# A change to a kernel

A Trainium2 kernel in Tile. Each change is traced through the code before it is run; then its result is given, and at the end why.

## The inputs

From the reference program:

~~~python
D_MODEL = 1024
BATCH = 1
SEQ = 1024
DEPTH = 1
DEC_BATCH = 8
DEC_SEQ = 1
PAST_LEN = 8192
PAGE_SIZE = 128
CONF_CH = D_MODEL // 2
CONF_KW = 31
N_HEADS = 4
HEAD_K = 128
HEAD_V = 128
QK_DIM = N_HEADS * HEAD_K
V_DIM = N_HEADS * HEAD_V
QKV_DIM = 2 * QK_DIM + V_DIM
SHORT_KW = 4
CHUNK = 64
D_FF = -(-(8 * D_MODEL) // (3 * 256)) * 256
RMS_EPS = 1e-6
LN_EPS = 1e-5
O_GLU_A = CONF_CH
O_GLU_B = 2 * CONF_CH
O_QKV = O_GLU_B + QKV_DIM
O_Z = O_QKV + V_DIM
O_BETA = O_Z + N_HEADS
O_ALPHA = O_BETA + N_HEADS
O_MERGE_A = O_ALPHA + D_MODEL
IN_DIM = O_MERGE_A + D_MODEL
kernel_name = "hybrid_conformer_gdn_adaln_step"
_first_inputs = setup_inputs
_narrow_inputs = setup_inputs
~~~

The reference program's inputs, by name, type and shape:

~~~text
x_prompt: float32 [1, 1024, 1024]
x_sample: float32 [8, 1, 1024]
c_prompt: float32 [1, 1024]
c_sample: float32 [8, 1024]
state_conformer_conv: float32 [1, 8, 30, 512]
state_short_conv: float32 [1, 8, 3, 1536]
state_delta: float32 [1, 8, 4, 128, 128]
w_ada: float32 [1, 1024, 6144]
b_ada: float32 [1, 6144]
norm1_g: float32 [1, 1024]
w_in: float32 [1, 1024, 5128]
conf_dw_w: float32 [1, 31, 512]
conf_dw_b: float32 [1, 512]
conf_ln_g: float32 [1, 512]
conf_ln_b: float32 [1, 512]
w_conf_out: float32 [1, 512, 1024]
short_conv_w: float32 [1, 4, 1536]
a_log: float32 [1, 4]
dt_bias: float32 [1, 4]
delta_norm_g: float32 [1, 128]
w_delta_out: float32 [1, 512, 1024]
w_merge_out: float32 [1, 1024, 1024]
norm2_g: float32 [1, 1024]
w_ffn_in: float32 [1, 1024, 5632]
w_ffn_out: float32 [1, 2816, 1024]
final_norm_g: float32 [1024]
~~~

## The kernel

This version passes the check below.

~~~python
from contextlib import ExitStack
import numpy as np
import concourse.bass as bass
import concourse.tile as tile
from concourse import mybir
from concourse._compat import with_exitstack
from concourse.masks import make_identity
F32 = mybir.dt.float32
F32R = mybir.dt.float32r
AF = mybir.ActivationFunctionType
ALU = mybir.AluOpType
AX = mybir.AxisListType
PSUM = bass.MemoryType.PSUM
DRAM = bass.MemoryType.DRAM
P = 128
NP = 1024
NS = 8
T = NP + NS
NCH = T // 3
KD = 8
NH = 4
NCK = 8
KW = 31
SW = 4
NF = 22
RMS_EPS = 1e-6
LN_EPS = 1e-5
FGROUPS = (6, 6, 5, 5)
NHALF = 8
_PAR = [("g1", 8), ("g2", 8), ("gf", 8), ("bada", 48), ("cdw", 4 * KW), ("cdb", 4),
        ("clg", 4), ("clb", 4), ("scw", 12 * SW), ("dng", 1), ("alog", 4), ("dtb", 4)]
POFF = {}
_o = 0
for _n, _w in _PAR:
    POFF[_n] = (_o, _w)
    _o += _w
NPAR = _o
GLU_A, GLU_B, QT0, KT0, VT0, ZT0, MA0, MB0 = 0, 4, 8, 12, 16, 20, 24, 32
@with_exitstack
def trunk_step(ctx, tc, I, O):
    nc = tc.nc
    V, A, G, PE, SP = nc.vector, nc.scalar, nc.gpsimd, nc.tensor, nc.sync
    cst = ctx.enter_context(tc.tile_pool(name="cst", bufs=1))
    hp = ctx.enter_context(tc.tile_pool(name="hp", bufs=16))
    dp = ctx.enter_context(tc.tile_pool(name="dp", bufs=14))
    fp = ctx.enter_context(tc.tile_pool(name="fp", bufs=6))
    up_ = ctx.enter_context(tc.tile_pool(name="up", bufs=2))
    wp = ctx.enter_context(tc.tile_pool(name="wp", bufs=2))
    tp = ctx.enter_context(tc.tile_pool(name="tp", bufs=NHALF))
    cp = ctx.enter_context(tc.tile_pool(name="cp", bufs=3))
    sm = ctx.enter_context(tc.tile_pool(name="sm", bufs=2))
    pp = ctx.enter_context(tc.tile_pool(name="pp", bufs=8, space=PSUM))
    dr = ctx.enter_context(tc.tile_pool(name="dr", bufs=1, space=DRAM))
    def slot_h(name, dt=F32):
        return hp.tile([P, T], dt, tag="h", name=name)
    def slot(name, dt=F32):
        return dp.tile([P, T], dt, tag="d", name=name)
    def slot_f(name, dt=F32):
        return fp.tile([P, T], dt, tag="f", name=name)
    def slot_u(name, dt=F32):
        return up_.tile([P, NP + 30], dt, tag="u", name=name)
    def bank(name):
        return pp.tile([P, 512], F32, tag="ps", name=name)
    def half(name):
        return tp.tile([P, 512], F32, tag="t", name=name)
    def chunk(name):
        return cp.tile([P, NCH], F32, tag="c", name=name)
    ident = cst.tile([P, P], F32, name="ident")
    make_identity(nc, ident)
    ones = cst.tile([P, 32], F32, name="ones")
    V.memset(ones, 1.0)
    sel = cst.tile([P, P], F32, name="sel")
    V.memset(sel, 0.0)
    for g in range(4):
        V.memset(sel[32 * g:32 * g + 1, :], 1.0)
    eps6 = cst.tile([P, 1], F32, name="eps6")
    V.memset(eps6, RMS_EPS)
    eps5 = cst.tile([P, 1], F32, name="eps5")
    V.memset(eps5, LN_EPS)
    par = cst.tile([P, NPAR], F32, name="par")
    cT = cst.tile([P, KD, 32], F32, name="cT")
    SP.dma_start(cT, I["cT"])
    A.activation(cT, cT, AF.Silu)
    def pr(name, i, n=1):
        o = POFF[name][0]
        return par[:, o + i:o + i + n]
    mods = cst.tile([P, 6, KD, 9], F32, name="mods")
    SH1, SC1, GT1, SH2, SC2, GT2 = range(6)
    def split(dst_hi, dst_lo, src):
        A.activation(dst_hi, src, AF.Copy)
        G.tensor_tensor(dst_lo, src, dst_hi.bitcast(F32), ALU.subtract)
    def vsplit(dst_hi, dst_lo, src):
        A.activation(dst_hi, src, AF.Copy)
        V.tensor_tensor(dst_lo, src, dst_hi.bitcast(F32), ALU.subtract)
    def weights(src, n):
        raw = wp.tile([P, 1024], F32, tag="raw", name="raw", bufs=1)
        SP.dma_start(raw[:, :n], src)
        hi = wp.tile([P, 1024], F32R, tag="hi", name="whi")
        lo = wp.tile([P, 1024], F32R, tag="lo", name="wlo")
        split(hi[:, :n], lo[:, :n], raw[:, :n])
        return hi, lo
    def passes(w, xs, k, off):
        hi, lo = w
        s = slice(off + k * P, off + k * P + P)
        return ((hi[:, s], xs[k][0]), (hi[:, s], xs[k][1]), (lo[:, s], xs[k][0]))
    def product(w, xs, nk, n, off=0, name="mm"):
        ps = bank(name)
        i, last = 0, 3 * nk - 1
        for k in range(nk):
            for l, r in passes(w, xs, k, off):
                PE.matmul(ps[:, :NCH], l, r[:, n * NCH:(n + 1) * NCH], start=i == 0, stop=i == last)
                i += 1
        return ps
    def rows_sum(srcs, c0, c1):
        w4 = (c1 - c0) // 4
        ps = bank("rs")
        for i, s in enumerate(srcs):
            for g in range(4):
                PE.matmul(ps[32 * g:32 * g + 32, :w4], ones, s[:, c0 + g * w4:c0 + (g + 1) * w4],
                          start=i == 0, stop=i == len(srcs) - 1)
        return ps, w4
    def rows_bcast(dst, rows, c0, w4):
        for g in range(4):
            ps = bank("rb")
            PE.matmul(ps[:, :w4], sel[32 * g:32 * g + 32, :], rows[32 * g:32 * g + 32, :w4],
                      start=True, stop=True)
            A.activation(dst[:, c0 + g * w4:c0 + (g + 1) * w4], ps[:, :w4], AF.Copy)
    def rstd(dst, srcs, c0, c1, n, eps):
        ps, w4 = rows_sum(srcs, c0, c1)
        r = half("rr")
        A.activation(r[:, :w4], ps[:, :w4], AF.Sqrt, scale=1.0 / n, bias=eps)
        V.reciprocal(r[:, :w4], r[:, :w4])
        rows_bcast(dst, r, c0, w4)
    def ada_out(ps, n, dsts):
        rw = half("adr")
        A.activation(rw[:, :n], ps[:, :n], AF.Copy)
        for j in range(n // P):
            pt = bank("adt")
            PE.transpose(pt[:, :P], rw[:, j * P:(j + 1) * P], ident)
            for g in range(4):
                mod, kt = dsts[g][j]
                V.tensor_scalar(mods[:, mod, kt, :], pt[:, 32 * g:32 * g + 9],
                                pr("bada", mod * KD + kt), None, ALU.add)
    def ada_round(srcs, n, dsts, pool_tile):
        ps = bank("ada")
        per = 1024 // (4 * n)
        for d in range(KD // per):
            raw = pool_tile()
            SP.dma_start(raw[:, :1024], srcs[d])
            for kk in range(per):
                k = d * per + kk
                for g in range(4):
                    c = kk * 4 * n + g * n
                    PE.matmul(ps[32 * g:32 * g + 32, :n], cT[:, k, :], raw[:, c:c + n],
                              start=k == 0, stop=k == KD - 1)
        ada_out(ps, n, dsts)
    x = [slot(f"x{k}") for k in range(KD)]
    for k in range(KD):
        SP.dma_start(x[k], I["x"][:, k, :])
    SP.dma_start(par, I["par"])
    sq = []
    for k in range(KD):
        s = slot_f("sq")
        A.activation(s, x[k], AF.Square)
        sq.append(s)
    rb = slot("rb1")
    rstd(rb, sq, 0, T, 1024.0, eps6)
    a1 = cst.tile([P, KD, 9], F32, name="a1")
    hs = [(slot_h(f"hh{k}", F32R), slot_h(f"hl{k}", F32R)) for k in range(KD)]
    def modulate(xk, r, a_, sh, hi, lo, tmp, c0, c1):
        p1 = min(c1, NP)
        V.scalar_tensor_tensor(tmp[:, c0:p1], xk[:, c0:p1], a_[:, 0:1], r[:, c0:p1], ALU.mult, ALU.mult)
        if c1 > NP:
            s = slice(NP, T)
            V.tensor_tensor(tmp[:, s], xk[:, s], r[:, s], ALU.mult)
            V.tensor_tensor(tmp[:, s], tmp[:, s], a_[:, 1:9], ALU.mult)
            V.tensor_tensor(tmp[:, s], tmp[:, s], sh[:, 1:9], ALU.add)
        A.activation(tmp[:, c0:p1], tmp[:, c0:p1], AF.Identity, bias=sh[:, 0:1])
        A.activation(hi[:, c0:c1], tmp[:, c0:c1], AF.Copy)
        V.tensor_tensor(lo[:, c0:c1], tmp[:, c0:c1], hi[:, c0:c1].bitcast(F32), ALU.subtract)
    for j in range(4):
        ada_round([I["wada1"][j, d] for d in range(4)], P,
                  [[(SC1, 2 * j)], [(SH1, 2 * j)], [(SC1, 2 * j + 1)], [(SH1, 2 * j + 1)]],
                  lambda: slot("adw"))
        for k in (2 * j, 2 * j + 1):
            V.tensor_scalar(a1[:, k, :], mods[:, SC1, k, :], 1.0, pr("g1", k), ALU.add, ALU.mult)
            modulate(x[k], rb, a1[:, k, :], mods[:, SH1, k, :], hs[k][0], hs[k][1], slot_f("ht"), 0, T)
    hb, lb = weights(I["wba"], KD * 8)
    ba_ps = [bank("ba") for _ in range(3)]
    w0 = weights(I["win"][KT0], 1024)
    k0_ps = [bank("k0") for _ in range(3)]
    for k in range(KD):
        for n in range(3):
            for i, (l, r) in enumerate(((hb, 0), (hb, 1), (lb, 0))):
                PE.matmul(ba_ps[n][:8, :NCH], l[:, k * 8:k * 8 + 8], hs[k][r][:, n * NCH:(n + 1) * NCH],
                          start=k == 0 and i == 0, stop=k == KD - 1 and i == 2)
        for n in range(3):
            for i, (l, r) in enumerate(passes(w0, hs, k, 0)):
                PE.matmul(k0_ps[n][:, :NCH], l, r[:, n * NCH:(n + 1) * NCH],
                          start=k == 0 and i == 0, stop=k == KD - 1 and i == 2)
    ba = slot_f("ba")
    for n in range(3):
        A.activation(ba[:8, n * NCH:(n + 1) * NCH], ba_ps[n][:8, :NCH], AF.Copy)
    bat = cst.tile([P, 8, 9], F32, name="bat")
    V.memset(bat, 0.0)
    bps = bank("bat")
    for c in range(NCK):
        PE.transpose(bps[:, c * 8:c * 8 + 8], ba[:8, c * P:(c + 1) * P], ident[:8, :8])
    PE.transpose(bps[:8, 64:72], ba[:8, NP:T], ident[:8, :8])
    V.tensor_copy(bat[:, :, 0:8], bps[:, 0:64].rearrange("p (c e) -> p e c", e=8))
    V.tensor_copy(bat[:8, :, 8], bps[:8, 64:72])
    gt = half("gates")
    triu = gt[:, 0:P]
    V.memset(triu, 1.0)
    G.affine_select(triu, triu, [[1, P]], ALU.is_ge, 0.0, base=0, channel_multiplier=-1)
    ax, eg_, den, z_, z2_, ser = (gt[:, P + 36 * i:P + 36 * i + 36].rearrange("p (h c) -> p h c", h=NH)
                                  for i in range(6))
    beta = cst.tile([P, NH, 9], F32, name="beta")
    A.activation(beta, bat[:, 0:4, :], AF.Sigmoid)
    def bc9(ap):
        return ap.unsqueeze(2).to_broadcast([P, NH, 9])
    V.tensor_tensor(ax, bat[:, 4:8, :], bc9(pr("dtb", 0, 4)), ALU.add)
    V.tensor_scalar(eg_, ax, -1.0, None, ALU.mult)
    V.tensor_tensor(eg_, eg_, ax, ALU.min)
    A.activation(eg_, eg_, AF.Exp)
    V.tensor_scalar(den, eg_, 2.0, None, ALU.add)
    V.reciprocal(den, den)
    V.tensor_tensor(z_, eg_, den, ALU.mult)
    V.tensor_tensor(z2_, z_, z_, ALU.mult)
    V.tensor_scalar(ser, z2_, 2.0 / 17, 2.0 / 15, ALU.mult, ALU.add)
    for d in (13, 11, 9, 7, 5, 3, 1):
        V.tensor_tensor(ser, ser, z2_, ALU.mult)
        V.tensor_scalar(ser, ser, 2.0 / d, None, ALU.add)
    V.tensor_tensor(ser, ser, z_, ALU.mult)
    V.scalar_tensor_tensor(ser, ax, 0.0, ser, ALU.max, ALU.add)
    nea = cst.tile([P, NH], F32, name="nea")
    A.activation(nea, pr("alog", 0, 4), AF.Exp)
    V.tensor_scalar(nea, nea, -1.0, None, ALU.mult)
    gg = cst.tile([P, 32], F32, name="gg")
    V.tensor_tensor(gg.rearrange("p (h c) -> p h c", h=NH), ser[:, :, 0:8],
                    nea.unsqueeze(2).to_broadcast([P, NH, 8]), ALU.mult)
    bg = cst.tile([P, NH, 2], F32, name="bg")
    V.tensor_copy(bg[:, :, 0], beta[:, :, 8])
    V.tensor_tensor(bg[:, :, 1], ser[:, :, 8], nea, ALU.mult)
    gps = bank("gc")
    PE.matmul(gps[:32, :P], gg, triu, start=True, stop=True)
    gch = half("gcT")
    gcT = gch[:32, :P]
    V.tensor_copy(gcT, gps[:32, :P])
    gcd = dr.tile([32, P], F32, name="gcd")
    SP.dma_start(gcd, gcT)
    gps2 = bank("gct")
    PE.transpose(gps2[:, :32], gcT, ident[:32, :32])
    gct = cst.tile([P, 32], F32, name="gct")
    V.tensor_copy(gct, gps2[:, :32])
    glast = cst.tile([P, 32], F32, name="glast")
    SP.dma_start(glast, gcd[:, P - 1:P].rearrange("c o -> o c").partition_broadcast(P))
    egc = cst.tile([P, 32], F32, name="egc")
    A.activation(egc, gct, AF.Exp)
    negc = cst.tile([P, 32], F32, name="negc")
    V.tensor_scalar(negc, egc, -1.0, None, ALU.mult)
    kde = cst.tile([P, 32], F32, name="kde")
    V.tensor_tensor(kde, glast, gct, ALU.subtract)
    A.activation(kde, kde, AF.Exp)
    egl = cst.tile([P, 32], F32, name="egl")
    A.activation(egl, glast, AF.Exp)
    xs4 = cst.tile([P, 12, NS, SW], F32, name="xs4")
    SP.dma_start(xs4[:, :, :, 0:3], I["sshort"])
    nsp = cst.tile([P, 12, 3], F32, name="nsp")
    def qkv_tile(mt, ps3=None):
        i = mt - QT0
        w = None if ps3 else weights(I["win"][mt], 1024)
        R = slot_f("R")
        V.memset(R[:, 0:3], 0.0)
        for n in range(3):
            ps = ps3[n] if ps3 else product(w, hs, KD, n)
            e = NCH if n < 2 else NCH - NS
            A.activation(R[:, 3 + n * NCH:3 + n * NCH + e], ps[:, :e], AF.Copy)
            if n == 2:
                V.tensor_copy(xs4[:, i, :, 3], ps[:, e:NCH])
        V.tensor_copy(nsp[:, i, :], R[:, NP:NP + 3])
        acc = slot("cv")
        V.tensor_scalar(acc[:, :NP], R[:, 0:NP], pr("scw", i * SW), None, ALU.mult)
        for t in range(1, SW):
            V.scalar_tensor_tensor(acc[:, :NP], R[:, t:t + NP], pr("scw", i * SW + t), acc[:, :NP],
                                   ALU.mult, ALU.add)
        A.activation(acc[:, :NP], acc[:, :NP], AF.Silu)
        return acc
    sk, rq, rqe, wj = (cst.tile([P, 32], F32, name=n_) for n_ in ("sk", "rq", "rqe", "wj"))
    ss = cst.tile([P, NH, 2, 8], F32, name="ss")
    pd = dr.tile([P, NCK, 3, NH * P], F32, name="pd")
    md, xd, ud = (dr.tile([4, NH, NCK, 32, 32], F32, name=n_) for n_ in ("md", "xd", "ud"))
    kT, M = [], []
    def diag(t_, r, cols):
        return t_[r, :NP].rearrange("p (c i) -> p c i", c=NCK)[:, :, cols]
    def blk(t_, c4):
        return t_[:, c4:c4 + 4].unsqueeze(2).to_broadcast([P, 4, P])
    def c4v(ap):
        return ap.rearrange("p (c e) -> p c e", c=4)
    for h in range(NH):
        kh = qkv_tile(KT0 + h, k0_ps if h == 0 else None)
        qh = qkv_tile(QT0 + h)
        vh = qkv_tile(VT0 + h)
        kT.append(kh)
        nps = bank("ns")
        for i, s in enumerate((kh, qh)):
            t_ = slot_f("nsq")
            A.activation(t_[:, :NP], s[:, :NP], AF.Square)
            for g in range(4):
                PE.matmul(nps[32 * g:32 * g + 32, i * 256:(i + 1) * 256], ones, t_[:, g * 256:(g + 1) * 256],
                          start=True, stop=True)
        rw = half("nr")
        A.activation(rw, nps, AF.Copy)
        ntp = bank("nt")
        for i in range(4):
            PE.transpose(ntp[:, i * P:(i + 1) * P], rw[:, i * P:(i + 1) * P], ident)
        V.tensor_copy(ss[:, h].rearrange("p i (g f) -> p i f g", f=2),
                      ntp.rearrange("p (i f g e) -> p i f g e", i=2, f=2, g=4)[:, :, :, :, 0])
        hc = slice(8 * h, 8 * h + 8)
        A.activation(sk[:, hc], ss[:, h, 0, :], AF.Sqrt, bias=eps6)
        A.activation(rq[:, hc], ss[:, h, 1, :], AF.Sqrt, bias=eps6)
        V.reciprocal(rq[:, hc], rq[:, hc])
        V.tensor_scalar(rq[:, hc], rq[:, hc], float(P) ** -0.5, None, ALU.mult)
        V.tensor_tensor(rqe[:, hc], rq[:, hc], egc[:, hc], ALU.mult)
        V.tensor_scalar(wj[:, hc], ss[:, h, 0, :], RMS_EPS, None, ALU.add)
        V.reciprocal(wj[:, hc], wj[:, hc])
        V.tensor_tensor(wj[:, hc], wj[:, hc], beta[:, h, 0:8], ALU.mult)
        Mh = slot(f"M{h}")
        M.append(Mh)
        SP.dma_start(pd[:, :, 0, h * P:(h + 1) * P], qh[:, :NP].rearrange("p (c e) -> p c e", c=NCK))
        for hf in range(2):
            c0 = 8 * h + 4 * hf
            em = half("em")
            SP.dma_start(em, gcd[c0:c0 + 4, :].rearrange("c t -> (c t)").partition_broadcast(P))
            V.tensor_tensor(c4v(em), c4v(em), blk(gct, c0), ALU.subtract)
            G.affine_select(c4v(em), c4v(em), [[0, 4], [1, P]], ALU.is_ge, -1.0e4, base=0,
                            channel_multiplier=-1)
            A.activation(em, em, AF.Exp)
            mp, qp, vp = bank("mp"), bank("qp"), bank("vp")
            for c in range(4):
                cs = slice((4 * hf + c) * P, (4 * hf + c + 1) * P)
                b_ = slice(c * P, (c + 1) * P)
                PE.matmul(mp[:, b_], kh[:, cs], kh[:, cs], start=True, stop=True)
                PE.matmul(qp[:, b_], kh[:, cs], qh[:, cs], start=True, stop=True)
            for c in range(4):
                cs = slice((4 * hf + c) * P, (4 * hf + c + 1) * P)
                PE.transpose(vp[:, c * P:(c + 1) * P], vh[:, cs], ident)
            pt_ = half("pt")
            V.tensor_tensor(pt_, qp, em, ALU.mult)
            SP.dma_start(pd[:, 4 * hf:4 * hf + 4, 1, h * P:(h + 1) * P], c4v(pt_))
            for c in range(4):
                cs = slice((4 * hf + c) * P, (4 * hf + c + 1) * P)
                b_ = slice(c * P, (c + 1) * P)
                V.scalar_tensor_tensor(Mh[:, cs], mp[:, b_], wj[:, c0 + c:c0 + c + 1], em[:, b_],
                                       ALU.mult, ALU.mult)
                A.activation(vh[:, cs], vp[:, b_], AF.Copy, scale=sk[:, c0 + c:c0 + c + 1])
        SP.dma_start(pd[:, :, 2, h * P:(h + 1) * P], vh[:, :NP].rearrange("p (c e) -> p c e", c=NCK))
        for a in range(4):
            r = slice(32 * a, 32 * a + 32)
            SP.dma_start(md[a, h].rearrange("c p i -> p c i"), diag(Mh, r, r))
    D, X, Tm = slot("D"), slot("X"), slot("Xt")
    SP.dma_start(D[:, :1024], md.rearrange("a h c p i -> (a h c) (p i)"))
    V.memset(X[:, :1024], 0.0)
    X3 = X[:, :1024].rearrange("p (i e) -> p i e", i=32)
    D3 = D[:, :1024].rearrange("p (j i) -> p j i", j=32)
    V.memset(X[:, 0:1024:33], 1.0)
    T3 = Tm[:, :1024].rearrange("p (i e) -> p i e", i=32)
    for j in range(31):
        n = 31 - j
        V.tensor_tensor(T3[:, :n, :j + 1], D3[:, j, j + 1:].unsqueeze(2).to_broadcast([P, n, j + 1]),
                        X3[:, j, :j + 1].unsqueeze(1).to_broadcast([P, n, j + 1]), ALU.mult)
        V.tensor_tensor(X3[:, j + 1:, :j + 1], X3[:, j + 1:, :j + 1], T3[:, :n, :j + 1], ALU.subtract)
    V.tensor_copy(T3, X3.rearrange("p i e -> p e i"))
    TT = []
    for h in range(NH):
        t_ = slot(f"TT{h}")
        V.memset(t_[:, :NP], 0.0)
        TT.append(t_)
    flat = "a h c p i -> (a h c) (p i)"
    SP.dma_start(xd.rearrange(flat), X[:, :1024])
    SP.dma_start(ud.rearrange(flat), Tm[:, :1024])
    for h in range(NH):
        for a in range(4):
            r = slice(32 * a, 32 * a + 32)
            for dst, src in ((M[h], xd), (TT[h], ud)):
                SP.dma_start(diag(dst, r, r), src[a, h].rearrange("c p i -> p c i"))
    for h in range(NH):
        for b in range(2):
            r0, r1 = slice(64 * b, 64 * b + 32), slice(64 * b + 32, 64 * b + 64)
            wps = bank("w32")
            for c in range(NCK):
                o = c * P
                PE.matmul(wps[r1, c * 32:c * 32 + 32], M[h][r0, o + r1.start:o + r1.stop],
                          M[h][r0, o + r0.start:o + r0.stop], start=True, stop=True)
            W = half("W32")
            A.activation(W[r1, :256], wps[r1, :256], AF.Copy)
            zqs = bank("z32")
            for c in range(NCK):
                o = c * P
                PE.matmul(zqs[r0, c * 32:c * 32 + 32], W[r1, c * 32:c * 32 + 32],
                          TT[h][r1, o + r1.start:o + r1.stop], start=True, stop=True)
            A.activation(diag(TT[h], r0, r1), zqs[r0, :256].rearrange("p (c i) -> p c i", c=NCK), AF.Copy,
                         scale=-1.0)
            if b == 0:
                zps = bank("y32")
                for c in range(NCK):
                    o = c * P
                    PE.matmul(zps[r1, c * 32:c * 32 + 32], TT[h][r1, o + r1.start:o + r1.stop],
                              W[r1, c * 32:c * 32 + 32], start=True, stop=True)
                A.activation(diag(M[h], r1, r0), zps[r1, :256].rearrange("p (c i) -> p c i", c=NCK), AF.Copy,
                             scale=-1.0)
                V.memset(diag(M[h], r0, r1), 0.0)
    s0, s1 = slice(0, 64), slice(64, 128)
    for h in range(NH):
        wps = bank("w64")
        for c in range(NCK):
            o = c * P
            PE.matmul(wps[s1, c * 64:c * 64 + 64], M[h][s0, o + 64:o + 128], M[h][s0, o:o + 64],
                      start=True, stop=True)
        W = half("W64")
        A.activation(W[s1, :], wps[s1, :], AF.Copy)
        zqs = bank("y64")
        for c in range(NCK):
            o = c * P
            PE.matmul(zqs[s0, c * 64:c * 64 + 64], W[s1, c * 64:c * 64 + 64], TT[h][s1, o + 64:o + 128],
                      start=True, stop=True)
        A.activation(diag(TT[h], s0, s1), zqs[s0, :].rearrange("p (c i) -> p c i", c=NCK), AF.Copy, scale=-1.0)
    S = cst.tile([P, 512], F32, name="S")
    oss = cst.tile([P, 32], F32, name="oss")
    ov = M
    oss3 = oss.rearrange("p (h c) -> p h c", h=NH)
    def h4(ap):
        return ap.rearrange("p (h e) -> p h e", h=NH)
    for c in range(NCK):
        cs = slice(c * P, (c + 1) * P)
        def col(t_, h):
            return t_[:, 8 * h + c:8 * h + c + 1]
        qc, pc, vc = half("qc"), half("pc"), half("vc")
        for i, t_ in enumerate((qc, pc, vc)):
            if i or c:
                SP.dma_start(t_, pd[:, c, i, :])
        kp = bank("kp")
        for h in range(NH):
            PE.transpose(kp[:, h * P:(h + 1) * P], kT[h][:, cs], ident)
        kd = half("kd")
        V.tensor_tensor(h4(kd), h4(kp), kde[:, c:32:8].unsqueeze(2).to_broadcast([P, NH, P]), ALU.mult)
        if c:
            ks = bank("ks")
            for h in range(NH):
                e = slice(h * P, (h + 1) * P)
                PE.matmul(ks[:, e], kT[h][:, cs], S[:, e], start=True, stop=True)
                V.scalar_tensor_tensor(vc[:, e], ks[:, e], col(negc, h), vc[:, e], ALU.mult, ALU.add)
            qs = bank("qs")
            t1 = half("t1")
            for h in range(NH):
                e = slice(h * P, (h + 1) * P)
                PE.matmul(qs[:, e], qc[:, e], S[:, e], start=True, stop=True)
                A.activation(t1[:, e], qs[:, e], AF.Copy, scale=col(rqe, h))
        ty = bank("ty")
        vh = half("vh")
        for h in range(NH):
            e = slice(h * P, (h + 1) * P)
            PE.matmul(ty[:, e], TT[h][:, cs], vc[:, e], start=True, stop=True)
            A.activation(vh[:, e], ty[:, e], AF.Copy, scale=col(wj, h))
        ds_ = bank("ds")
        for h in range(NH):
            e = slice(h * P, (h + 1) * P)
            PE.matmul(ds_[:, e], kd[:, e], vh[:, e], start=True, stop=True)
            if c:
                V.scalar_tensor_tensor(S[:, e], S[:, e], col(egl, h), ds_[:, e], ALU.mult, ALU.add)
            else:
                V.tensor_copy(S[:, e], ds_[:, e])
        po = bank("po")
        for h in range(NH):
            e = slice(h * P, (h + 1) * P)
            end_pe = PE.matmul(po[:, e], pc[:, e], vh[:, e], start=True, stop=True)
            if c:
                V.scalar_tensor_tensor(ov[h][:, cs], po[:, e], col(rq, h), t1[:, e], ALU.mult, ALU.add)
            else:
                V.tensor_scalar(ov[h][:, cs], po[:, e], col(rq, h), None, ALU.mult)
        osq = half("osq")
        for h in range(NH):
            e = slice(h * P, (h + 1) * P)
            A.activation(osq[:, e], ov[h][:, cs], AF.Square)
        end_v = V.tensor_reduce(oss3[:, :, c], h4(osq), AX.X, ALU.add)
    end_sp = SP.dma_start(O["ndp"], S)
    SP.dma_start(O["nsp"], nsp)
    us = slot_f("us")[:, :4 * NS * KW].rearrange("p (m b t) -> p m b t", m=4, b=NS)
    SP.dma_start(us[:, :, :, 0:KW - 1], I["sconf"])
    ca = []
    for m in range(4):
        wb = weights(I["win"][GLU_B + m], 1024)
        sgm = [chunk("sgm") for _ in range(3)]
        for n in range(3):
            ps = product(wb, hs, KD, n)
            A.activation(sgm[n], ps[:, :NCH], AF.Sigmoid)
        wa = weights(I["win"][GLU_A + m], 1024)
        u = slot_u("u")
        V.memset(u[:, 0:30], 0.0)
        for n in range(3):
            ps = product(wa, hs, KD, n)
            e = NCH if n < 2 else NCH - NS
            V.tensor_tensor(u[:, 30 + n * NCH:30 + n * NCH + e], ps[:, :e], sgm[n][:, :e], ALU.mult)
            if n == 2:
                V.tensor_tensor(us[:, m, :, KW - 1], ps[:, e:NCH], sgm[n][:, e:NCH], ALU.mult)
        SP.dma_start(O["ncp"][:, m, :], u[:, NP:NP + 30])
        acc = slot_f("ca")
        V.tensor_scalar(acc[:, :NP], u[:, 0:NP], pr("cdw", m * KW), pr("cdb", m), ALU.mult, ALU.add)
        for t in range(1, KW):
            V.scalar_tensor_tensor(acc[:, :NP], u[:, t:t + NP], pr("cdw", m * KW + t), acc[:, :NP],
                                   ALU.mult, ALU.add)
        ca.append(acc)
    SP.dma_start(O["ncs"], us[:, :, :, 1:KW])
    for m in range(4):
        t_ = half("cs")
        t3 = t_[:, :NS * KW].rearrange("p (b t) -> p b t", b=NS)
        V.tensor_tensor(t3, us[:, m], pr("cdw", m * KW, KW).unsqueeze(1).to_broadcast([P, NS, KW]), ALU.mult)
        V.tensor_reduce(ca[m][:, NP:T], t3, AX.X, ALU.add)
        V.tensor_scalar(ca[m][:, NP:T], ca[m][:, NP:T], pr("cdb", m), None, ALU.add)
    for i, mod in enumerate((GT1, SC2, SH2, GT2)):
        ada_round([I["wada2"][i, d] for d in range(KD)], 256,
                  [[(mod, 2 * g), (mod, 2 * g + 1)] for g in range(4)],
                  lambda: wp.tile([P, 1024], F32, tag="raw", name="raw", bufs=1))
    with tc.issue_after(end_v.ins), tc.issue_after(end_sp.ins):
        SP.dma_start(O["nss"], xs4[:, :, :, 1:4])
        sch = half("sc")
        sc = sch[:, :12 * NS * SW].rearrange("p (m b t) -> p m b t", m=12, b=NS)
        scw = pr("scw", 0, 12 * SW).rearrange("p (m t) -> p m t", t=SW).unsqueeze(2)
        for m in range(12):
            V.tensor_tensor(sc[:, m], xs4[:, m], scw[:, m].to_broadcast([P, NS, SW]), ALU.mult)
        ys = cst.tile([P, 12, NS], F32, name="ys")
        V.tensor_reduce(ys, sc, AX.X, ALU.add)
        A.activation(ys, ys, AF.Silu)
        pads = half("pads")
        V.memset(pads, 0.0)
        pad3 = pads.rearrange("p (i r) -> p i r", r=32)
        V.tensor_copy(pad3[:, 0:12, :NS], ys)
        pkt = bank("pkt")
        for i, src in enumerate((4, 0, 8)):
            for h in range(NH):
                PE.matmul(pkt[32 * h:32 * h + 32, i * P:(i + 1) * P], pad3[:, src + h, :], ident,
                          start=True, stop=True)
        smr, smt = half("smr"), half("smt")
        kr, vn, egs, scr = (smr[:, i * P:(i + 1) * P] for i in range(4))
        qr, vr, os_, dg = (smt[:, i * P:(i + 1) * P] for i in range(4))
        V.tensor_copy(kr, pkt[:, 0:P])
        V.tensor_copy(qr, pkt[:, P:2 * P])
        V.tensor_copy(vr, pkt[:, 2 * P:3 * P])
        srow = cst.tile([P, 8], F32, name="srow")
        V.memset(srow, 0.0)
        for h in range(NH):
            SP.dma_start(srow[32 * h:32 * h + 8, 0:2], bg[:8, h, :])
        skq = bank("skq")
        for h in range(NH):
            kq = half("kq")
            V.memset(kq, 0.0)
            V.tensor_copy(kq[:, 0:232:33], ys[:, 4 + h, :])
            V.tensor_copy(kq[:, 256:488:33], ys[:, h, :])
            kq4 = kq.rearrange("p (i b r) -> p i b r", i=2, b=NS)
            st = [half("sd") for _ in range(2)]
            for q2 in range(2):
                SP.dma_start(st[q2], I["sdelta"][:, h, q2 * 512:(q2 + 1) * 512])
            for i in range(2):
                for b in range(NS):
                    PE.matmul(skq[32 * h:32 * h + 32, i * P:(i + 1) * P], kq4[:, i, b, :],
                              st[b // 4][:, b % 4 * P:(b % 4 + 1) * P], start=b == 0, stop=b == NS - 1)
        V.tensor_tensor(scr, kr, kr, ALU.mult)
        V.tensor_reduce(srow[:, 2:3], scr, AX.X, ALU.add)
        V.tensor_tensor(scr, qr, qr, ALU.mult)
        V.tensor_reduce(srow[:, 3:4], scr, AX.X, ALU.add)
        V.tensor_tensor(scr, kr, qr, ALU.mult)
        V.tensor_reduce(srow[:, 4:5], scr, AX.X, ALU.add)
        rk2 = cst.tile([P, 2], F32, name="rk2")
        A.activation(rk2, srow[:, 2:4], AF.Sqrt, bias=eps6)
        V.reciprocal(rk2, rk2)
        V.tensor_scalar(rk2[:, 1:2], rk2[:, 1:2], float(P) ** -0.5, None, ALU.mult)
        sg = cst.tile([P, 4], F32, name="sg")
        A.activation(sg[:, 0:1], srow[:, 1:2], AF.Exp)
        V.scalar_tensor_tensor(sg[:, 1:2], sg[:, 0:1], -1.0, rk2[:, 0:1], ALU.mult, ALU.mult)
        V.scalar_tensor_tensor(vn, skq[:, 0:P], sg[:, 1:2], vr, ALU.mult, ALU.add)
        V.tensor_scalar(vn, vn, srow[:, 0:1], None, ALU.mult)
        V.tensor_tensor(sg[:, 2:3], srow[:, 4:5], rk2[:, 0:1], ALU.mult)
        V.tensor_tensor(sg[:, 2:3], sg[:, 2:3], rk2[:, 1:2], ALU.mult)
        V.tensor_tensor(sg[:, 3:4], sg[:, 0:1], rk2[:, 1:2], ALU.mult)
        V.tensor_scalar(os_, vn, sg[:, 2:3], None, ALU.mult)
        V.scalar_tensor_tensor(os_, skq[:, P:2 * P], sg[:, 3:4], os_, ALU.mult, ALU.add)
        V.tensor_tensor(scr, os_, os_, ALU.mult)
        sos = cst.tile([P, 1], F32, name="sos")
        V.tensor_reduce(sos, scr, AX.X, ALU.add)
        A.activation(sos, sos, AF.Sqrt, scale=1.0 / P, bias=eps6)
        V.reciprocal(sos, sos)
        V.tensor_scalar(os_, os_, sos[:, 0:1], None, ALU.mult)
        ops = bank("ops")
        PE.transpose(ops[:, :P], os_, ident)
        oTs = cst.tile([P, NH, NS], F32, name="oTs")
        V.tensor_copy(oTs, ops[:, :P].rearrange("p (h r) -> p h r", h=NH)[:, :, :NS])
        V.tensor_scalar(kr, kr, rk2[:, 0:1], None, ALU.mult)
        V.tensor_scalar(dg, ident, sg[:, 0:1], None, ALU.mult)
        V.memset(scr, 1.0)
        egp = bank("egp")
        PE.matmul(egp[:, :P], scr, dg, start=True, stop=True)
        V.tensor_copy(egs, egp[:, :P])
        hot = cst.tile([P, NS], F32, name="hot")
        V.tensor_reduce(hot, ident.rearrange("p (h r) -> p r h", h=NH)[:, :NS, :], AX.X, ALU.add)
        for q2 in range(2):
            vm = half("vm")
            V.tensor_tensor(c4v(vm), vn.unsqueeze(1).to_broadcast([P, 4, P]),
                            hot[:, 4 * q2:4 * q2 + 4].unsqueeze(2).to_broadcast([P, 4, P]), ALU.mult)
            for h in range(NH):
                up = bank("up")
                PE.matmul(up, kr[32 * h:32 * h + 32, :], vm[32 * h:32 * h + 32, :], start=True, stop=True)
                st = half("st2")
                SP.dma_start(st, I["sdelta"][:, h, q2 * 512:(q2 + 1) * 512])
                for b in range(4):
                    e = slice(b * P, (b + 1) * P)
                    cl = 32 * h + 4 * q2 + b
                    V.scalar_tensor_tensor(st[:, e], st[:, e], egs[:, cl:cl + 1], up[:, e], ALU.mult, ALU.add)
                SP.dma_start(O["nds"][:, h, q2 * 512:(q2 + 1) * 512], st)
    ta = []
    with tc.issue_after(end_pe.ins):
        for m in range(KD):
            wm = weights(I["win"][MA0 + m], 1024)
            t_ = slot("ta")
            for n in range(3):
                ps = product(wm, hs, KD, n)
                A.activation(t_[:, n * NCH:(n + 1) * NCH], ps[:, :NCH], AF.Sigmoid)
            ta.append(t_)
    ps, w4 = rows_sum(ca, 0, T)
    mr = half("mr")
    A.activation(mr[:, :w4], ps[:, :w4], AF.Copy, scale=1.0 / 512)
    mu = slot_u("mu")
    rows_bcast(mu, mr, 0, w4)
    sq = []
    for m in range(4):
        V.tensor_tensor(ca[m], ca[m], mu[:, :T], ALU.subtract)
        s = slot_f("csq")
        A.activation(s, ca[m], AF.Square)
        sq.append(s)
    rc = slot_u("rc")
    rstd(rc, sq, 0, T, 512.0, eps5)
    cas = []
    for m in range(4):
        V.tensor_tensor(ca[m], ca[m], rc[:, :T], ALU.mult)
        A.activation(ca[m], ca[m], AF.Silu, scale=pr("clg", m), bias=pr("clb", m))
        sl = (slot_f, slot, slot_f, slot_u)[m]
        hi, lo = sl("cah", F32R), sl("cal", F32R)
        split(hi[:, :T], lo[:, :T], ca[m])
        cas.append((hi, lo))
    wc = None
    for m in range(KD):
        if m % 2 == 0:
            wc = weights(I["wco"][m // 2], 1024)
        for n in range(3):
            ps = product(wc, cas, 4, n, off=(m % 2) * 512)
            c = slice(n * NCH, (n + 1) * NCH)
            V.tensor_tensor(ta[m][:, c], ta[m][:, c], ps[:, :NCH], ALU.mult)
    ro = cst.tile([P, 32], F32, name="ro")
    A.activation(ro, oss, AF.Sqrt, scale=1.0 / P, bias=eps6)
    V.reciprocal(ro, ro)
    os2 = []
    for h in range(NH):
        og = slot_f("og")
        for hf in range(2):
            op = bank("op")
            for c in range(4):
                cc = 4 * hf + c
                cs = slice(cc * P, (cc + 1) * P)
                V.tensor_scalar(ov[h][:, cs], ov[h][:, cs], ro[:, 8 * h + cc:8 * h + cc + 1], None, ALU.mult)
                PE.transpose(op[:, c * P:(c + 1) * P], ov[h][:, cs], ident)
            A.activation(og[:, hf * 512:(hf + 1) * 512], op, AF.Copy, scale=pr("dng", 0))
        A.activation(og[:, NP:T], oTs[:, h, :], AF.Copy, scale=pr("dng", 0))
        w = weights(I["win"][ZT0 + h], 1024)
        sl = slot if h < 3 else slot_u
        hi, lo = sl("oh", F32R), sl("ol", F32R)
        for n in range(3):
            c = slice(n * NCH, (n + 1) * NCH)
            ps = product(w, hs, KD, n)
            z = chunk("z")
            A.activation(z, ps[:, :NCH], AF.Silu)
            V.tensor_tensor(og[:, c], og[:, c], z, ALU.mult)
            vsplit(hi[:, c], lo[:, c], og[:, c])
        os2.append((hi, lo))
    sbs, wd = {}, {}
    def merge_gate(m):
        wm = weights(I["win"][MB0 + m], 1024)
        sbs[m] = slot_f("sb")
        for n in range(3):
            ps = product(wm, hs, KD, n)
            A.activation(sbs[m][:, n * NCH:(n + 1) * NCH], ps[:, :NCH], AF.Sigmoid)
    def second(m):
        if m % 2 == 0:
            wd[0] = weights(I["wdo"][m // 2], 1024)
        for n in range(3):
            ps = product(wd[0], os2, 4, n, off=(m % 2) * 512)
            c = slice(n * NCH, (n + 1) * NCH)
            V.tensor_tensor(sbs[m][:, c], sbs[m][:, c], ps[:, :NCH], ALU.mult)
            V.tensor_tensor(ta[m][:, c], ta[m][:, c], sbs[m][:, c], ALU.add)
    AHEAD = 3
    for m in range(KD + AHEAD):
        if m < KD:
            merge_gate(m)
        if m >= AHEAD:
            second(m - AHEAD)
    ms = []
    for m in range(KD):
        hi, lo = slot_h("mh", F32R), slot_h("ml", F32R)
        for n in range(3):
            c = slice(n * NCH, (n + 1) * NCH)
            vsplit(hi[:, c], lo[:, c], ta[m][:, c])
        ms.append((hi, lo))
    x2 = [(slot_f if k < 6 else slot_u)(f"x2{k}") for k in range(KD)]
    for k in range(KD):
        SP.dma_start(x2[k][:, :T], I["x"][:, k, :])
    def residual(xk, ps, gate, c0, c1):
        p1 = min(c1, NP)
        V.scalar_tensor_tensor(xk[:, c0:p1], ps[:, :p1 - c0], gate[:, 0:1], xk[:, c0:p1], ALU.mult, ALU.add)
        if c1 > NP:
            t_ = sm.tile([P, NS], F32, tag="rs8", name="rs8")
            V.tensor_tensor(t_, ps[:, NP - c0:c1 - c0], gate[:, 1:9], ALU.mult)
            V.tensor_tensor(xk[:, NP:T], xk[:, NP:T], t_, ALU.add)
    for m in range(KD):
        w = weights(I["wmo"][m], 1024)
        for n in range(3):
            ps = product(w, ms, KD, n)
            residual(x2[m], ps, mods[:, GT1, m, :], n * NCH, (n + 1) * NCH)
    a2 = a1
    for k in range(KD):
        V.tensor_scalar(a2[:, k, :], mods[:, SC2, k, :], 1.0, pr("g2", k), ALU.add, ALU.mult)
    sq = []
    for k in range(KD):
        s = slot("sq2")
        A.activation(s, x2[k][:, :T], AF.Square)
        sq.append(s)
    rb2 = slot("rb2")
    rstd(rb2, sq, 0, T, 1024.0, eps6)
    h2 = []
    for k in range(KD):
        hi, lo = slot_h("h2h", F32R), slot_h("h2l", F32R)
        modulate(x2[k], rb2, a2[:, k, :], mods[:, SH2, k, :], hi, lo, slot("h2t"), 0, T)
        h2.append((hi, lo))
    f0 = 0
    for nf in FGROUPS:
        act = []
        for f in range(f0, f0 + nf):
            wg = weights(I["wfi"][f], 1024)
            wu = weights(I["wfi"][NF + f], 1024)
            hi, lo = slot("ah", F32R), slot("al", F32R)
            gs = [chunk("gs") for _ in range(3)]
            for n in range(3):
                ps = product(wg, h2, KD, n)
                A.activation(gs[n], ps[:, :NCH], AF.Silu)
            for n in range(3):
                c = slice(n * NCH, (n + 1) * NCH)
                ps = product(wu, h2, KD, n)
                V.tensor_tensor(gs[n], gs[n], ps[:, :NCH], ALU.mult)
                A.activation(hi[:, c], gs[n], AF.Copy)
                V.tensor_tensor(lo[:, c], gs[n], hi[:, c].bitcast(F32), ALU.subtract)
            act.append((hi, lo))
        for m in range(KD):
            w = weights(I["wfo"][m][:, f0 * P:(f0 + nf) * P], nf * P)
            for n in range(3):
                ps = product(w, act, nf, n)
                residual(x2[m], ps, mods[:, GT2, m, :], n * NCH, (n + 1) * NCH)
        f0 += nf
    sq = []
    for k in range(KD):
        s = slot("sq3")
        A.activation(s, x2[k][:, :T], AF.Square)
        sq.append(s)
    rb3 = slot("rb3")
    rstd(rb3, sq, 0, T, 1024.0, eps6)
    for k in range(KD):
        V.scalar_tensor_tensor(x2[k][:, :T], x2[k][:, :T], pr("gf", k), rb3, ALU.mult, ALU.mult)
        SP.dma_start(O["y"][:, k, :], x2[k][:, :T])
_OUTS = {"y": (P, KD, T), "ncp": (P, 4, 30), "ncs": (P, 4, NS, 30), "nsp": (P, 12, 3), "nss": (P, 12, NS, 3),
         "ndp": (P, NH * P), "nds": (P, NH, NS * P)}
def _layout(i):
    def f(a):
        return np.asarray(a)
    def cols(v, n):
        return f(v).reshape(n, P).T
    def tiles(w, mt=P):
        w = f(w)
        k, n = w.shape
        return np.ascontiguousarray(
            w.reshape(k // P, P, n // mt, mt).transpose(2, 1, 0, 3).reshape(n // mt, P, (k // P) * mt))
    d = {}
    xa = np.concatenate([f(i["x_prompt"])[0], f(i["x_sample"])[:, 0]], 0)
    d["x"] = np.ascontiguousarray(xa.reshape(T, KD, P).transpose(2, 1, 0))
    c9 = np.concatenate([f(i["c_prompt"]), f(i["c_sample"])], 0)
    cT = np.zeros((P, KD, 32), np.float32)
    cT[:, :, :9] = c9.reshape(9, KD, P).transpose(2, 1, 0)
    d["cT"] = cT
    par = {
        "g1": cols(i["norm1_g"][0], 8), "g2": cols(i["norm2_g"][0], 8), "gf": cols(i["final_norm_g"], 8),
        "bada": cols(i["b_ada"][0], 48),
        "cdw": f(i["conf_dw_w"])[0].reshape(KW, 4, P).transpose(2, 1, 0).reshape(P, 4 * KW),
        "cdb": cols(i["conf_dw_b"][0], 4), "clg": cols(i["conf_ln_g"][0], 4), "clb": cols(i["conf_ln_b"][0], 4),
        "scw": f(i["short_conv_w"])[0].reshape(SW, 12, P).transpose(2, 1, 0).reshape(P, 12 * SW),
        "dng": f(i["delta_norm_g"])[0].reshape(P, 1),
        "alog": np.repeat(f(i["a_log"])[0][None], P, 0), "dtb": np.repeat(f(i["dt_bias"])[0][None], P, 0),
    }
    d["par"] = np.ascontiguousarray(np.concatenate([par[n] for n, _ in _PAR], 1))
    wa = f(i["w_ada"])[0].reshape(KD, P, 6, KD, P)
    a = wa[:, :, 0:2][:, :, ::-1]
    a = a.reshape(4, 2, P, 2, 4, 2, P)
    d["wada1"] = np.ascontiguousarray(a.transpose(4, 0, 2, 1, 5, 3, 6).reshape(4, 4, P, 1024))
    b = wa[:, :, [2, 4, 3, 5]].reshape(KD, P, 4, 1024)
    d["wada2"] = np.ascontiguousarray(b.transpose(2, 0, 1, 3))
    w = f(i["w_in"])[0]
    zq = 1024 + 1536 + 512
    main = np.concatenate([w[:, :zq], w[:, zq + 8:]], 1)
    d["win"] = tiles(main)
    d["wba"] = tiles(w[:, zq:zq + 8], 8)[0]
    for n, s in (("wco", "w_conf_out"), ("wdo", "w_delta_out")):
        t = tiles(f(i[s])[0])
        d[n] = np.ascontiguousarray(t.reshape(4, 2, P, 512).transpose(0, 2, 1, 3).reshape(4, P, 1024))
    d["wmo"] = tiles(f(i["w_merge_out"])[0])
    d["wfi"] = tiles(f(i["w_ffn_in"])[0])
    d["wfo"] = tiles(f(i["w_ffn_out"])[0])
    d["sconf"] = np.ascontiguousarray(f(i["state_conformer_conv"])[0].reshape(NS, KW - 1, 4, P).transpose(3, 2, 0, 1))
    d["sshort"] = np.ascontiguousarray(f(i["state_short_conv"])[0].reshape(NS, SW - 1, 12, P).transpose(3, 2, 0, 1))
    d["sdelta"] = np.ascontiguousarray(f(i["state_delta"])[0].transpose(2, 1, 0, 3).reshape(P, NH, NS * P))
    return d
def kernel(**inputs):
    import concourse.bacc as _bacc
    import concourse.tile as _tile
    from concourse.bass_utils import run_bass_kernel_spmd as _run
    nc = _bacc.Bacc("TRN2", target_bir_lowering=False, num_devices=1)
    arrays, I, O = {}, {}, {}
    for n, a in _layout(inputs).items():
        arrays[f"in_{n}_dram"] = a
        I[n] = nc.dram_tensor(f"in_{n}_dram", a.shape, mybir.dt.from_np(a.dtype), kind="ExternalInput").ap()
    for n, s in _OUTS.items():
        O[n] = nc.dram_tensor(f"out_{n}_dram", s, F32, kind="ExternalOutput").ap()
    with _tile.TileContext(nc, schedule_with_timeline_sim=True) as tc:
        trunk_step(tc, I, O)
    r = _run(nc, [arrays], core_ids=[0]).results[0]
    g = {n: np.asarray(r[f"out_{n}_dram"]) for n in _OUTS}
    y = g["y"].transpose(2, 1, 0).reshape(T, KD * P)
    return (
        np.ascontiguousarray(y[:NP])[None],
        np.ascontiguousarray(y[NP:])[:, None],
        np.ascontiguousarray(g["ncp"].transpose(2, 1, 0).reshape(1, 1, KW - 1, 512)),
        np.ascontiguousarray(g["ncs"].transpose(2, 3, 1, 0).reshape(1, NS, KW - 1, 512)),
        np.ascontiguousarray(g["nsp"].transpose(2, 1, 0).reshape(1, 1, SW - 1, 1536)),
        np.ascontiguousarray(g["nss"].transpose(2, 3, 1, 0).reshape(1, NS, SW - 1, 1536)),
        np.ascontiguousarray(g["ndp"].reshape(P, NH, P).transpose(1, 0, 2))[None, None],
        np.ascontiguousarray(g["nds"].reshape(P, NH, NS, P).transpose(2, 1, 0, 3))[None],
    )
~~~

## The check

Each version is built for the chip and then run in the instruction-level simulator with its race detector on. The run must end, and the outputs must be finite and agree with the reference within bounds. A version can fail by a data race, a semaphore race, a deadlock, NaN or inf, wrong values, a read of memory that it has not written, or a refusal by the build. The simulator fills memory that was never written with NaN and refuses most reads of bytes that still belong to an earlier tile. Tile gives a tile its slot at its first write; tiles of one tag take their slots in the order in which the code first writes them, while other ready work may be reordered; a deadlock over slots is found when the kernel is built. The race detector takes semaphore waits and drains, with what follows from them, as order. Queue order serves between TensorE's matmuls and transposes, except in the row-tile case below; on another engine it does not order a compute instruction's write after an earlier compute instruction's read, whatever the distance. It also counts as data races, when nothing orders them, two engines on one PSUM bank and 32-partition quadrant, reads included; two matmuls from different row tiles of one tiling mode into one bank and quadrant; and two Pool instructions in which different Q7 cores both read or both write the same 16 partitions, the cores being counted from each operand's start partition. A wait on an engine's compute instruction covers its earlier compute instructions. Most reads of SBUF or PSUM bytes last written under another tensor's name are refused, padding included.

## Change 1, to the kernel above

~~~diff
--- before.py
+++ after.py
@@ -25,8 +25,8 @@
 NF = 22
 RMS_EPS = 1e-6
 LN_EPS = 1e-5
-FGROUPS = (6, 6, 5, 5)
-NHALF = 8
+FGROUPS = (7, 7, 7, 1)
+NHALF = 5
 _PAR = [("g1", 8), ("g2", 8), ("gf", 8), ("bada", 48), ("cdw", 4 * KW), ("cdb", 4),
         ("clg", 4), ("clb", 4), ("scw", 12 * SW), ("dng", 1), ("alog", 4), ("dtb", 4)]
 POFF = {}
@@ -42,14 +42,18 @@
     V, A, G, PE, SP = nc.vector, nc.scalar, nc.gpsimd, nc.tensor, nc.sync
     cst = ctx.enter_context(tc.tile_pool(name="cst", bufs=1))
     hp = ctx.enter_context(tc.tile_pool(name="hp", bufs=16))
-    dp = ctx.enter_context(tc.tile_pool(name="dp", bufs=14))
+    dp = ctx.enter_context(tc.tile_pool(name="dp", bufs=12))
+    lp = ctx.enter_context(tc.tile_pool(name="lp", bufs=2))
+    kp_ = ctx.enter_context(tc.tile_pool(name="kp", bufs=1))
     fp = ctx.enter_context(tc.tile_pool(name="fp", bufs=6))
     up_ = ctx.enter_context(tc.tile_pool(name="up", bufs=2))
     wp = ctx.enter_context(tc.tile_pool(name="wp", bufs=2))
     tp = ctx.enter_context(tc.tile_pool(name="tp", bufs=NHALF))
     cp = ctx.enter_context(tc.tile_pool(name="cp", bufs=3))
     sm = ctx.enter_context(tc.tile_pool(name="sm", bufs=2))
-    pp = ctx.enter_context(tc.tile_pool(name="pp", bufs=8, space=PSUM))
+    pp = ctx.enter_context(tc.tile_pool(name="pp", bufs=3, space=PSUM))
+    pg = ctx.enter_context(tc.tile_pool(name="pg", bufs=4, space=PSUM))
+    pk = ctx.enter_context(tc.tile_pool(name="pk", bufs=1, space=PSUM))
     dr = ctx.enter_context(tc.tile_pool(name="dr", bufs=1, space=DRAM))
     def slot_h(name, dt=F32):
         return hp.tile([P, T], dt, tag="h", name=name)
@@ -60,7 +64,13 @@
     def slot_u(name, dt=F32):
         return up_.tile([P, NP + 30], dt, tag="u", name=name)
     def bank(name):
+        return pg.tile([P, 512], F32, tag="pg", name=name)
+    def bank_m(name):
         return pp.tile([P, 512], F32, tag="ps", name=name)
+    def bank_k(name):
+        return pk.tile([P, 512], F32, tag="pk", name=name)
+    def slot_l(name, dt=F32):
+        return lp.tile([P, T], dt, tag="l", name=name)
     def half(name):
         return tp.tile([P, 512], F32, tag="t", name=name)
     def chunk(name):
@@ -104,7 +114,7 @@
         s = slice(off + k * P, off + k * P + P)
         return ((hi[:, s], xs[k][0]), (hi[:, s], xs[k][1]), (lo[:, s], xs[k][0]))
     def product(w, xs, nk, n, off=0, name="mm"):
-        ps = bank(name)
+        ps = bank_m(name)
         i, last = 0, 3 * nk - 1
         for k in range(nk):
             for l, r in passes(w, xs, k, off):
@@ -135,7 +145,7 @@
         rw = half("adr")
         A.activation(rw[:, :n], ps[:, :n], AF.Copy)
         for j in range(n // P):
-            pt = bank("adt")
+            pt = bank_k("adt")
             PE.transpose(pt[:, :P], rw[:, j * P:(j + 1) * P], ident)
             for g in range(4):
                 mod, kt = dsts[g][j]
@@ -188,7 +198,7 @@
     hb, lb = weights(I["wba"], KD * 8)
     ba_ps = [bank("ba") for _ in range(3)]
     w0 = weights(I["win"][KT0], 1024)
-    k0_ps = [bank("k0") for _ in range(3)]
+    k0_ps = [bank_m("k0") for _ in range(3)]
     for k in range(KD):
         for n in range(3):
             for i, (l, r) in enumerate(((hb, 0), (hb, 1), (lb, 0))):
@@ -435,14 +445,16 @@
         cs = slice(c * P, (c + 1) * P)
         def col(t_, h):
             return t_[:, 8 * h + c:8 * h + c + 1]
-        qc, pc, vc = half("qc"), half("pc"), half("vc")
-        for i, t_ in enumerate((qc, pc, vc)):
-            if i or c:
-                SP.dma_start(t_, pd[:, c, i, :])
-        kp = bank("kp")
+        ld = slot_l("ld")
+        pc, vc = ld[:, 0:512], ld[:, 512:1024]
+        SP.dma_start(ld[:, :1024], pd[:, c, 1:3, :].rearrange("p i e -> p (i e)"))
+        if c:
+            qc = kp_.tile([P, 512], F32, tag="qc", name="qc")
+            SP.dma_start(qc, pd[:, c, 0, :])
+        kp = bank_k("kp")
         for h in range(NH):
             PE.transpose(kp[:, h * P:(h + 1) * P], kT[h][:, cs], ident)
-        kd = half("kd")
+        kd = kp_.tile([P, 512], F32, tag="kd", name="kd", bufs=2)
         V.tensor_tensor(h4(kd), h4(kp), kde[:, c:32:8].unsqueeze(2).to_broadcast([P, NH, P]), ALU.mult)
         if c:
             ks = bank("ks")
@@ -642,7 +654,7 @@
     for m in range(4):
         V.tensor_tensor(ca[m], ca[m], rc[:, :T], ALU.mult)
         A.activation(ca[m], ca[m], AF.Silu, scale=pr("clg", m), bias=pr("clb", m))
-        sl = (slot_f, slot, slot_f, slot_u)[m]
+        sl = (slot_f, slot_l, slot_f, slot_u)[m]
         hi, lo = sl("cah", F32R), sl("cal", F32R)
         split(hi[:, :T], lo[:, :T], ca[m])
         cas.append((hi, lo))
@@ -670,7 +682,7 @@
             A.activation(og[:, hf * 512:(hf + 1) * 512], op, AF.Copy, scale=pr("dng", 0))
         A.activation(og[:, NP:T], oTs[:, h, :], AF.Copy, scale=pr("dng", 0))
         w = weights(I["win"][ZT0 + h], 1024)
-        sl = slot if h < 3 else slot_u
+        sl = (slot, slot, slot_l, slot_u)[h]
         hi, lo = sl("oh", F32R), sl("ol", F32R)
         for n in range(3):
             c = slice(n * NCH, (n + 1) * NCH)
@@ -744,7 +756,8 @@
         for f in range(f0, f0 + nf):
             wg = weights(I["wfi"][f], 1024)
             wu = weights(I["wfi"][NF + f], 1024)
-            hi, lo = slot("ah", F32R), slot("al", F32R)
+            sl = slot_l if f - f0 == 6 else slot
+            hi, lo = sl("ah", F32R), sl("al", F32R)
             gs = [chunk("gs") for _ in range(3)]
             for n in range(3):
                 ps = product(wg, h2, KD, n)
~~~

### Trace

**Step 1. Hunks in order.**
- Constants: `FGROUPS` (6,6,5,5) → (7,7,7,1); `NHALF` 8 → 5, the slots of tag "t".
- Pools: `dp` 14 → 12; new `lp` (2) and `kp_`. PSUM `pp` 8 → 3, new `pg` (4) and `pk` (1).
- Helpers: `bank` now uses `pg`; new `bank_m` (`pp`), `bank_k` (`pk`) and `slot_l` (`lp`, [P, T]).
- `product` and `k0` use `bank_m`; `adt` uses `bank_k`.
- Chunk loop: `ld` holds `pc` and `vc` from one DMA; `qc` and `kd` come from `kp_`; `kp` uses `bank_k`.
- `cas[1]`, `os2[2]` and the seventh `act` pair move to `slot_l`.

**Step 2. Space.** Old: `dp` 14·4128 = 57792 B and `tp` 8·2048 = 16384 B. New: `dp` 12·4128 = 49536 plus `lp` 2·4128 = 8256 gives 57792; `tp` 5·2048 = 10240 plus `qc` 2048 plus `kd` 2·2048 gives 16384. The sum is the same to the byte. PSUM is 3+4+1 = 8 banks of 2 KiB, and the PSUM page gives 8 per partition. Everything fits.

**Step 3. New names.** Does a later assignment shadow a pool that a closure reads? `kp = bank_k("kp")` assigns `kp`, while the pool is `kp_`. `pg`, `pk` and `lp` are never reassigned; `pkt`, `pc` and `pt_` are different names. No closure is broken.

**Step 4. The merged load.** `pd` is [P, 8, 3, 512]. `pd[:, c, 1:3, :]` has i at step 512 and e at step 1, so `(i e)` merges to 1024 contiguous elements. Index 1 was written from `pt_`, index 2 from `vh`, index 0 from `qh`. The old loop put index 0 in `qc`, 1 in `pc` and 2 in `vc`; the new slices `ld[:, 0:512]` and `ld[:, 512:1024]` match. All chunks of planes 1 and 2 are written: `4 * hf:4 * hf + 4` for two halves, and the whole `vh[:, :NP]`. At c=0 `qc` is neither created nor read, since its matmul sits under `if c:`. At c=1 and c=7 it is loaded before use. Columns 1024..1031 of `ld` are not read. Tile tracks the pd dependencies as it did for the three separate loads.

**Step 5. Loop slots.** `ld` has two: c=2 waits for c=0's `po` and `ty` matmuls, which need nothing of c=2. `qc` has one, released by the `qs` matmuls. `kd` has two, released by `ds_`. The single `kp` bank is released by the V multiply. "t" now serves `t1`, `vh` and `osq` only. There is no cycle here.

**Step 6. Tag "t" with five.** The gates phase holds `gt` and `gch`: two. A head holds `nr`, `em` and `pt`. The tight place is the sample block, with first writes `sc`, `pads`, `smr`, `smt`, `kq`, `sd`, `sd`. Five are taken at `kq`. Does `sc` leave without the `sd` tiles? Its last reader is `V.tensor_reduce(ys, sc...)`, before `pads`' use; `pads` ends at the `pkt` matmuls. The two `sd` loads take those slots, giving `smr, smt, kq, sd, sd` = 5. At h=1 `kq` waits for a slot of h=0's three, freed by h=0's matmuls into `skq`. h=3 is alike. Later `smr`, `smt`, `vm` and `st2` make four. Exactly enough.

**Step 7. Tag "d" with twelve, early part.** `x` 8 + `rb` 1 leaves three for `adw`, each freed by its own matmuls. At head 3: four `kT`, four `M`, `qh`, `vh` = 10. `D`, `X`, `Tm` then give 8+3 = 11 once `qh` and `vh` go. TT0 is the twelfth. TT1 needs `D`, which ends with the j loop. TT2 and TT3 need `X` and `Tm`, whose last readers are the DMAs to `xd` and `ud`. Those DMAs stand after the TT memsets in the code but depend only on `X` and `Tm`, so ready work can be issued ahead. The same ability is needed by the first `sq` list: eight tiles in six "f" slots, drained by matmuls printed later. The four TT then fit: 4+4+4 = 12.

**Step 8. Tag "d", late part.** Eight `ta` take the slots of `kT` and `TT` after the chunk loop; `ov` holds four, so 12 are held. `oh`, `ol` of h=0 need two. `ov[0]` ends at its transposes, giving one. The second must come from `ov[1]`. Does `ov[1]` wait for `ol` of h=0? Its scaling needs `ro`, its transposes a "pg" bank, and its evacuation `og` of h=1 in "f". The "pg" tag has no product bank between, and `og` tiles are at most four of six "f" slots. `cas[0]` and `cas[2]` hold four of those, but the `wco` products that end them need only `ta` and `cas`. So `ov[1]` is freed independently; `ov[2]` and `ov[3]` likewise for h=1. Final holding is 8+4 = 12. h=2 uses `lp`, free after the `wco` products, and h=3 uses `up_` after `cas[3]`. No cycle, though this has no spare slot.

**Step 9. Feed-forward.** 7+7+7+1 = 22 = `NF`. Group one has six pairs in "d" (12) and one in "l" (2). `sq2`, `rb2` and `h2t` precede and end without `act`. Group two waits for group one's `wfo` products, which need only group one. Weights width is 7·128 = 896 ≤ 1024; the last slice is 21·128..22·128 = 2816, the row's end. For nf=1, `last` = 2 and start and stop are correct.

**Step 10. PSUM banks.** `ba` takes three of "pg" while `k0` takes all three of `pp`; no `product` comes before `qkv_tile(KT0...)` empties them. `mp`, `qp`, `vp` are three of four. `ada` holds one "pg" while `adt` uses `pk`. `skq` holds one, and `ops`, `egp` and `up` follow it. Row tiles: `rb` and `up` banks reused by another row group wait for the A or V read that followed the earlier matmul, so two row tiles do not meet in a bank.

**Step 11. `cas[1]` in `lp`.** Both `ld` slots are released by c=6 and c=7. `split` writes `[:, :T]` in full before the products read it. G touches SBUF only, on all 128 partitions, which is legal.

**Step 12. Weighing.** No fault was followed to a failure. The riskiest new access is `oh`/`ol` of h=0 taking the slots of `ov[0]` and `ov[1]`; `PE.transpose(op[:, c * P:(c + 1) * P], ov[h][:, cs], ident)`, into a "pg" bank, closes it. The remaining risk is a slot deadlock if the scheduler does not reach those transposes. The forecast is a pass.

Verdict before the run: it passes the check (chance of passing: 88 in 100).

### Result

The version passed the check.

## Why change 1 passed

A near version deadlocked:

~~~text
DeadlockException: Deadlock detected!
Tile oh_5862 (needed by I-5892, InstActivation from kernel.py::103) is waiting for a slot of tag 'd' of pool 'dp' (bufs=12); all of that tag's slots are held by oh_5622, oh_5742, ol_5623, ol_5743, ta_4456, ta_4541, ta_4626, ta_4711, ta_4796, ta_4881, ta_4966, ta_5051.
Tile x26_7208 (needed by I-7216, InstDMACopy from kernel.py::725) is waiting for a slot of tag 'u' of pool 'up' (bufs=2); all of that tag's slots are held by oh_5982, ol_5983.
Tile mm_6472 (needed by I-6473, InstMatmult from kernel.py::121) is waiting for a slot of tag 'ps' of pool 'pp' (bufs=3); all of that tag's slots are held by mm_6420, mm_6435, mm_6450.
[cut]
~~~

From that version to this one:

~~~diff
--- before.py
+++ after.py
@@ -655,5 +655,5 @@
         V.tensor_tensor(ca[m], ca[m], rc[:, :T], ALU.mult)
         A.activation(ca[m], ca[m], AF.Silu, scale=pr("clg", m), bias=pr("clb", m))
-        sl = (slot_f, slot, slot_f, slot_u)[m]
+        sl = (slot_f, slot_l, slot_f, slot_u)[m]
         hi, lo = sl("cah", F32R), sl("cal", F32R)
         split(hi[:, :T], lo[:, :T], ca[m])
@@ -683,5 +683,5 @@
         A.activation(og[:, NP:T], oTs[:, h, :], AF.Copy, scale=pr("dng", 0))
         w = weights(I["win"][ZT0 + h], 1024)
-        sl = slot if h < 3 else slot_u
+        sl = (slot, slot, slot_l, slot_u)[h]
         hi, lo = sl("oh", F32R), sl("ol", F32R)
         for n in range(3):
~~~

The tightest place is tag "d" at the four `oh`/`ol` pairs. `dp` has 12 slots. The eight `ta` tiles live until they are split into `ms`, and that comes after `second`. `second` calls `product(wd[0], os2, 4, n, ...)`, which reads all four pairs, so no pair leaves before the last is written. With `sl = slot if h < 3 else slot_u`, "d" would have to hold 8 + 6 = 14.

The near version's message shows exactly that: `oh_5862`, likely h=2, waits while eight `ta` and two `oh`/`ol` pairs hold all 12 slots. `x26_7208` waits on "u", held by `oh_5982` and `ol_5983`, likely h=3, which are also read by the blocked products.

`sl = (slot, slot, slot_l, slot_u)[h]` leaves 8 + 4 = 12 in "d". Pair h=2 goes to the two "l" slots, free once the `wco` products have read `cas[1]`. The four `ov` tiles leave after their transposes, which need no `oh`.

The rule is slot counting over tile lifetimes, from the code; the message confirms it. The near version differs in the `cas[1]` line too, so that line's effect alone was not run; no `cah` or `cal` tile is among the holders printed. The old `dp` of 14 covered 8 + 6.

On a chip. No chip run of this version is shown, and a pass in the simulator leaves that open.

The trace in hindsight. Step 8 decided it: "Final holding is 8+4 = 12", with h=2 in `lp` and h=3 in `up_`. The recount agrees: `dp` plus `lp` is 57792 B, the "t" side 16384 B, and the sample block takes five "t" slots. Step 12 names `oh`/`ol` of h=0 as the riskiest access; the near run deadlocked on a later pair, likely h=2, which step 8 had also placed. Steps 7 and 8 rested partly on the scheduler issuing ready work early (the DMAs to `xd` and `ud`, the `ov` transposes); the pass settles both doubts for the build.

To carry over. When a pool shrinks and some of its tiles move to another pool, count every tile alive together up to the first product that reads the whole list, and check that the target slots are free by then.
